# A change to a kernel

A Trainium2 kernel in raw Bass. Each change is traced through the code before it is run; then its result is given, and at the end why.

## The inputs

From the reference program:

~~~python
D_MODEL = 1024
BATCH = 1
SEQ = 256
DEPTH = 2
HEAD_DIM = 64
FOX_HEADS = 4
DIL_HEADS = 4
FOX_W = FOX_HEADS * HEAD_DIM
DIL_W = DIL_HEADS * HEAD_DIM
SSD_HEADS = 8
SSD_HEAD_DIM = 64
SSD_INNER = SSD_HEADS * SSD_HEAD_DIM
SSD_GROUPS = 2
SSD_HPG = SSD_HEADS // SSD_GROUPS
SSD_STATE = 128
SSD_CONV = 4
SSD_CHUNK = 128
SSD_CONV_CH = SSD_INNER + 2 * SSD_GROUPS * SSD_STATE
MIX_WIDTH = FOX_W + DIL_W + SSD_INNER
PROJ_SIZES = (FOX_W, FOX_W, FOX_W, FOX_HEADS, DIL_W, DIL_W, DIL_W, SSD_INNER, SSD_CONV_CH, SSD_HEADS)
IN_PROJ = sum(PROJ_SIZES)
Q_BLOCK = 128
DIL_CONFIGS = ((128, 1), (512, 4), (2048, 16))
ROPE_THETA = 500000.0
ROPE_DIM = HEAD_DIM // 4
MEM_LEN = 256
XA_HEADS = 4
XA_HEAD_DIM = D_MODEL // XA_HEADS
N_GROUPS = 4
EXPERTS_PER_GROUP = 8
N_EXPERTS = N_GROUPS * EXPERTS_PER_GROUP
TOP_K = 2
EXPERT_FF = 512
MOE_BLOCK = 128
EPS = 1e-6
kernel_name = "hybrid_fox_dilated_ssd_hmoe"
~~~

The reference program's inputs, by name, type and shape:

~~~text
x: float32 [1, 256, 1024]
mem: float32 [1, 256, 1024]
norm1_g: float32 [2, 1024]
w_in: float32 [2, 1024, 3084]
fox_fgate_b: float32 [2, 4]
fox_qn_g: float32 [2, 64]
fox_kn_g: float32 [2, 64]
dil_qn_g: float32 [2, 64]
dil_kn_g: float32 [2, 64]
ssd_conv_w: float32 [2, 4, 1024]
ssd_conv_b: float32 [2, 1024]
ssd_dt_bias: float32 [2, 8]
ssd_A_log: float32 [2, 8]
ssd_D: float32 [2, 8]
ssd_norm_g: float32 [2, 512]
w_out: float32 [2, 1024, 1024]
norm2_g: float32 [2, 1024]
mem_norm_g: float32 [2, 1024]
xa_wq: float32 [2, 1024, 1024]
xa_wkv: float32 [2, 1024, 2048]
xa_qn_g: float32 [2, 256]
xa_kn_g: float32 [2, 256]
xa_wo: float32 [2, 1024, 1024]
norm3_g: float32 [2, 1024]
router_wg: float32 [2, 1024, 4]
router_bg: float32 [2, 4]
router_we: float32 [2, 1024, 32]
router_be: float32 [2, 32]
exp_w1: float32 [2, 32, 1024, 512]
exp_w3: float32 [2, 32, 1024, 512]
exp_w2: float32 [2, 32, 512, 1024]
~~~

## The kernel

This version passes the check below. Parts that the changes do not touch are left out, as marked.

~~~python
from contextlib import ExitStack
import concourse.bass as bass
from concourse import mybir
F32 = mybir.dt.float32
I32 = mybir.dt.int32
ALU = mybir.AluOpType
ACT = mybir.ActivationFunctionType
AX = mybir.AxisListType
P = 128
DEPTH, S, D = 2, 256, 1024
NT = S // P
KC = D // P
# ... lines 13 to 16 left out
NE, FF = 32, 512
QUAD = 4
CAP = P // QUAD
NQ = NE // QUAD
NG, EPG = 4, 8
# ... lines 22 to 27 left out
for _n, _w in (("fox_qn_g", HD), ("fox_kn_g", HD), ("dil_qn_g", HD), ("dil_kn_g", HD), ("xa_qn_g", XD),
               ("xa_kn_g", XD), ("fox_fgate_b", NH), ("ssd_dt_bias", SH), ("ssd_A_log", SH), ("ssd_D", SH),
               ("router_bg", NG), ("router_be", NE)):
# ... lines 31 to 35 left out
for _n, _w in (("ident", P), ("tri", 3 * P), ("causal", 2 * P), ("dilated", 3 * P), ("cos", NT * 8),
               ("sin", NT * 8), ("slots", CAP), ("caps", 8), ("down", NE)):
# ... lines 38 to 46 left out
assert DENSE_TURNS * SLOTS == len(DENSE)
# ... lines 48 to 52 left out
def moe_slot(n, head):
    if head and n < SLOTS:
# ... lines 55 to 70 left out
def list_jobs():
# ... lines 72 to 101 left out
    return jobs + [("rank",), ("total",)]
NB = 8
def plan_banks():
    place, uses, n, held = {}, [0] * NB, 0, set()
    for job in list_jobs():
# ... lines 107 to 111 left out
        if job[0] == "y":
            held.add(b)
# ... lines 114 to 121 left out
V_STEPS, A_STEPS, G_STEPS = 97, 2, 19
# ... lines 123 to 127 left out
def trunk(nc, a, out):
    with ExitStack() as ctx:
        def sb(name, shape, dt=F32):
            return ctx.enter_context(nc.sbuf_tensor(name, shape, dt))
# ... lines 132 to 136 left out
        def at(s, l, n):
            return l * per_layer[s] + n
        ring = sb("ring", [P, SLOTS, UNIT])
        X = sb("X", [P, NT, D])
        H = sb("H", [P, NT, KC, P])
# ... lines 142 to 154 left out
        wr = sb("wr", [P, KC, NG + NE])
# ... lines 156 to 168 left out
        rg = sb("rg", [P, NT, 4, NG])
        passes = sb("passes", [P, 2])
        half = sb("half", [P, 16])
        passes_i = sb("passes_i", [P, DEPTH + 1], I32)
        over = sb("over", [P, 8])
        slot_no = sb("slot_no", [P, CAP])
        def view(buf, off, *shape):
            n = 1
            for x in shape:
                n *= x
            v = buf[:, off:off + n]
            if len(shape) == 1:
                return v
            names = "abcd"[:len(shape)]
            return v.rearrange(f"p ({' '.join(names)}) -> p {' '.join(names)}", **dict(zip(names, shape)))
# ... lines 184 to 199 left out
        mixT = H
# ... lines 201 to 208 left out
        lg = view(dqt_flat, 0, NT, NG + NE)
        first = view(dqt_flat, 128, NT, NE)
        em = view(dqt_flat, 192, NT, NE)
        oh = view(dqt_flat, 256, 2, NT, NE)
        gates = view(dqt_flat, 384, NT, NE)
        chosen = view(dqt_flat, 448, NT, NE)
        chosen_flat = view(dqt_flat, 448, NT * NE)
        rank = view(dqt_flat, 512, NT, NE)
# ... lines 217 to 224 left out
        XG = view(proj, 0, KC, P)
# ... lines 226 to 228 left out
        assert 1792 <= PROJ_HT - UNIT
# ... lines 230 to 233 left out
        def junk(k, t):
            if k == 0:
                return (YS, sq)[t]
            return H[:, t, :, :].rearrange("p a b -> p (a b)")
        def c_(name, *shape):
            o, w = CONST[name]
            return view(con, o, *(shape or (w,)))
# ... lines 241 to 243 left out
        def bc(ap, *shape):
            return ap.unsqueeze(len(ap.shape)).to_broadcast([P, *shape])
        ident, tri = c_("ident"), c_("tri")
        ones = tri[:, P:2 * P]
        bank = [ctx.enter_context(nc.psum_tensor(f"bank{b}", [P, 512], F32)) for b in range(NB)]
        B_GATH, B_SELT, B_UP, B_HIDT, B_DOWN, B_SCAT = (0, 1), 2, (3, 4), 5, (6, 7), (0, 1, 3, 4)
# ... lines 250 to 259 left out
        passes_known = sem("passes_known", 1)
        v_step = sem("v_step", V_STEPS)
# ... lines 262 to 292 left out
        g_shift, g_exp = sem("g_shift", 1), sem("g_exp", 1)
        e_shift, e_exp = sem("e_shift", 1), sem("e_exp", 1)
        chosen_ready = sem("chosen_ready", 1)
        units_used = sem("units_used")
        sel_ready, selg_ready = sem("sel_ready"), sem("selg_ready")
        gath_full, XG_ready = sem("gath_full"), sem("XG_ready")
        selt_full, SELT_ready = sem("selt_full"), sem("SELT_ready")
# ... lines 300 to 309 left out
        def bk(job):
            return bank[PLACE[job][0]]
        def full(job, l):
            b, k = PLACE[job]
            return bank_full[b], at(bank_full[b], l, k + 1)
# ... lines 315 to 322 left out
        def read(job):
            return bank_read[PLACE[job][0]]
        def alone(eng):
            eng.sem_inc(waits_passed, 1)
        def load_passes(eng, l):
            return eng.value_load(passes_i[0:1, bass.ds(l, 1)], min_val=0, max_val=8 * DEPTH)
        def moe_quads(eng, l, quad, head=None, new_pass=None):
            before = load_passes(eng, l)
            if head:
                head(0, before * NQ)
                alone(eng)
            with eng.Fori(1 if head else 0, NQ) as q:
                quad(q, before * NQ + q)
            eng.wait_ge(passes_known, at(passes_known, l, 2))
            alone(eng)
            more = eng.snap(load_passes(eng, l + 1) - before)
            with eng.If(more > 1):
                with eng.Fori(1, more) as ps:
                    if new_pass:
                        new_pass(before + ps)
                    with eng.Fori(0, NQ) as q:
                        quad(q, (before + ps) * NQ + q)
        def landed_by(n, slot, head, l, quads):
            a_layer = DENSE_TURNS - SHORT[slot]
            layers = l * a_layer + DENSE_TURNS if head else (l + 1) * a_layer
            return layers + quads * MOE_TURNS + sum(moe_slot(m, head) == slot for m in range(n + 1))
        block = ctx.enter_context(nc.Block())
        @block.sync
        def _(sp):
            for t in range(NT):
                sp.dma_start(X[:, t, :], a["x"][0, t * P:(t + 1) * P, :]).then_inc(x_in[t], 16)
            sp.dma_start(con[:, :], a["const"]).then_inc(const_in, 16)
            def dense(kind, i, l):
# ... lines 356 to 359 left out
                v = a[name][bass.ds(l, 1)].rearrange(rows, c=KC)
                return w, v[:, :, c0 + i * 512:c0 + i * 512 + w]
            with sp.Fori(0, DEPTH) as l:
                sp.wait_ge(passes_known, at(passes_known, l, 1))
                quads_before = sp.snap(load_passes(sp, l) * NQ)
                for n, (kind, i) in enumerate(DENSE):
# ... lines 366 to 368 left out
                    else:
                        sp.wait_ge(*full(last_use(DENSE[n - SLOTS]), l))
                        alone(sp)
                    w, src = dense(kind, i, l)
                    if kind == "fv":
                        place = ring_view(n % SLOTS, IN_COLS["fv"][1])
                        dt = a["w_in"][bass.ds(l, 1)].rearrange("a (p c) n -> p (a c) n", c=KC)[:, :, C_DT:C_DT + SH]
# ... lines 376 to 379 left out
                def quad(q, quads, head=False):
                    for n in HEAD_ORDER if head else range(MOE_UNITS):
                        name, i = ("exp_w1", "exp_w3", "exp_w2")[n // 4], n % 4
                        w = a[name][bass.ds(l, 1)].rearrange("a e k n -> (a e) k n")[bass.ds(q * QUAD, QUAD)]
                        if name == "exp_w2":
                            src = w.rearrange("e (p c) n -> p e c n", c=4)[:, :, i, :]
                        else:
                            src = w.rearrange("e (p c) n -> p e (c n)", c=KC)[:, :, i * 1024:(i + 1) * 1024]
                        slot = moe_slot(n, head)
                        if slot is None:
                            i = SPARE_UNITS.index(n)
                            sp.wait_ge(*full((("kv", 3, 1), ("ysT", NT - 1), ("xo", 1, XH - 1), ("router",))[i], l))
                            alone(sp)
                            sp.dma_start(spare[i].rearrange("p (e n) -> p e n", e=QUAD), src).then_inc(spare_in[i], 16)
                            continue
                        if head and n < SLOTS + SHIFT:
                            sp.wait_ge(*full(last_use(DENSE[len(DENSE) - SLOTS + slot]), l))
                            alone(sp)
                        elif head:
                            sp.wait_ge(units_used, quads * MOE_UNITS + MOE_UNITS + slot + 1)
                        else:
                            sp.wait_ge(units_used, quads * MOE_UNITS + SLOTS + n + 1)
                        sp.dma_start(ring[:, slot, :].rearrange("p (e n) -> p e n", e=QUAD), src
                                     ).then_inc(landed[slot], 16)
                moe_quads(sp, l, quad, head=lambda q, quads: quad(q, quads, head=True))
            tiles_added = sp.snap(load_passes(sp, DEPTH) * (NQ * NT))
            for t in range(NT):
                sp.wait_ge(x_added, tiles_added + t + 2 - NT)
                alone(sp)
                sp.dma_start(out[0, t * P:(t + 1) * P, :], X[:, t, :]).then_inc(x_out, 16)
            sp.wait_ge(x_out, 16 * NT)
        def small_loads(eng, l):
            def load(dst, src, done):
                eng.dma_start(dst, src).then_inc(done, 16)
            load(g_ch[:, :, :], a["gains"][bass.ds(l, 1)].rearrange("a p (i c) -> (a p) i c", c=KC), params_in)
            load(p_rows[:, :], a["chan"][bass.ds(l, 1)].rearrange("a k p -> (a k) p"), params_in)
            load(row[:, :], a["rows"][bass.ds(l, 1)].to_broadcast([P, ROWS_W]), params_in)
            load(wr[:, :, :], a["router"][bass.ds(l, 1)].rearrange("a p (c n) -> (a p) c n", c=KC), params_in)
# ... lines 418 to 420 left out
        def _(pool):
            nc.gpsimd.memset(half[:, :], -0.5).then_inc(half_set, 1)
            pool.wait_ge(half_set, 1)
            with pool.Fori(0, DEPTH) as l:
                steps = [0]
                def rsqrt(ap, n, ready, k, done):
                    pool.wait_ge(ready, at(ready, l, k))
                    alone(pool)
                    nc.gpsimd.tensor_scalar(ap, ap, 1.0 / n, EPS, ALU.mult, ALU.add).then_inc(g_step, 1)
                    steps[0] += 1
                    pool.wait_ge(g_step, at(g_step, l, steps[0]))
# ... lines 432 to 449 left out
                assert steps[0] == G_STEPS, ("G", steps)
        @block.scalar
        def _(act):
# ... lines 453 to 457 left out
            with act.Fori(0, DEPTH) as l:
                steps = [0]
                def link(ins):
                    steps[0] += 1
                    ins.then_inc(a_step, 1)
                    act.wait_ge(a_step, at(a_step, l, steps[0]))
                def copy_out(job, dst, src):
                    act.wait_ge(*full(job, l))
                    nc.scalar.copy(dst, src).then_inc(read(job), 1)
                def square_x(k, t):
                    nc.scalar.activation(junk(k, t), X[:, t, :], ACT.Square,
                                         accum_out=ss[:, 2 + t:3 + t]).then_inc(x_ss, 1)
                def norm_x(k, t):
                    act.wait_ge(x_rs, at(x_rs, l, NT * k + t + 1))
                    nc.scalar.activation(H[:, t], X[:, t, :].rearrange("p (q c) -> p c q", c=KC), ACT.Copy,
# ... lines 473 to 526 left out
                def take_kv(n, t):
# ... lines 528 to 530 left out
                    if n == 1:
                        act.wait_ge(*full(("kT", 0, t), l))
# ... lines 533 to 539 left out
                for k in range(len(HEADS) + 1):
                    if k < KC:
                        if k >= 2:
                            act.wait_ge(conv_gated, at(conv_gated, l, k - 1))
                        else:
                            act.wait_ge(*full(("fT", 1, 1), l))
# ... lines 546 to 567 left out
                for h in range(SH):
                    if h == 1:
                        for t in range(NT):
                            job = ("xsT", t)
                            act.wait_ge(*full(job, l))
                            nc.scalar.mul(XS[:, t, :], bk(job)[:, :], 0.5).then_inc(read(job), 1)
# ... lines 574 to 598 left out
                for j in range(len(CROSS) + 1):
                    if j < len(CROSS):
                        job = ("xs", *CROSS[j])
                        act.wait_ge(xmax, at(xmax, l, j + 1))
                        nc.scalar.activation(SCO[:, j % 2, 0, :], bk(job)[:, 0:S], ACT.Exp,
                                             bias=smax[:, j % 2, 0:1], scale=XD ** -0.5,
                                             accum_out=ssum[:, j % 2, 0:1]).then_inc(read(job), 1)
# ... lines 606 to 618 left out
                nc.scalar.activation(rg[:, :, 1, :], rg[:, :, 1, :], ACT.Exp).then_inc(g_exp, 1)
                act.wait_ge(e_shift, at(e_shift, l, 1))
                nc.scalar.activation(rt[:, :, 4:5], rt[:, :, 4:5], ACT.Exp).then_inc(e_exp, 1)
                assert steps[0] == A_STEPS, ("A", steps)
                act.wait_ge(passes_known, at(passes_known, l, 2))
# ... lines 624 to 626 left out
                def quad(q, quads):
                    act.wait_ge(selt_full, quads + 1)
                    nc.scalar.copy(SELT, bank[B_SELT][:, 0:S]).then_inc(SELT_ready, 1)
                    act.wait_ge(units_used, quads * MOE_UNITS + MOE_UNITS + 4)
                    nc.scalar.activation(SIGM, bank[B_UP[0]][:, :], ACT.Tanh, scale=0.5).then_inc(up_tanh, 1)
                    act.wait_ge(hidt_full, quads + 1)
                    nc.scalar.copy(HIDT, bank[B_HIDT][:, :].rearrange("p (c s) -> p c s", c=4)).then_inc(HIDT_ready, 1)
                    act.wait_ge(units_used, quads * MOE_UNITS + MOE_UNITS + 12)
                    for n in range(2):
                        last = nc.scalar.copy(YS[:, n * 512:(n + 1) * 512], bank[B_DOWN[n]][:, :])
                    last.then_inc(YS_ready, 1)
                def first_quad(q, quads):
                    quad(q, quads)
                    with act.If(l < DEPTH - 1):
                        load_mem(act)
                moe_quads(act, l, quad, head=first_quad)
        @block.vector
        def _(dve):
            v = nc.vector
            v.memset(passes[:, :], 0.0)
            v.memset(passes_i[:, :], 0).then_inc(passes_known, 1)
            for b in range(NB):
                dve.sem_inc(bank_read[b], 1)
            dve.sem_inc(vector_layer, 1)
            dve.sem_inc(x_added, 1)
            dve.sem_inc(units_used, MOE_UNITS)
            dve.wait_ge(const_in, 16)
            with dve.Fori(0, DEPTH) as l:
                steps = [0]
                def link(ins):
                    steps[0] += 1
                    ins.then_inc(v_step, 1)
                    dve.wait_ge(v_step, at(v_step, l, steps[0]))
                def gained(job, gain, dst):
                    dve.wait_ge(*full(job, l))
                    v.tensor_tensor(dst, bk(job)[:, :].rearrange("p (c s) -> p c s", c=4), bc(gain, 4, P), ALU.mult
                                    ).then_inc(read(job), 1)
                def copy4(job, dst):
                    dve.wait_ge(*full(job, l))
                    v.tensor_copy(dst, bk(job)[:, :].rearrange("p (c s) -> p c s", c=4)).then_inc(read(job), 1)
# ... lines 667 to 674 left out
                v.tensor_scalar(H[:, 1], X[:, 1, :].rearrange("p (q c) -> p c q", c=KC), ss[:, 3:4], None, ALU.mult
# ... lines 676 to 679 left out
                for t in range(NT):
                    dve.wait_ge(*copied(("in", "fv", t), l))
                    last = v.tensor_tensor(gate_in[:, t, :], pt[t][:, T_FF:T_FF + 12],
                                           view(row, ROWS["fox_fgate_b"][0], 12), ALU.add)
# ... lines 684 to 689 left out
                link(v.scalar_tensor_tensor(DTs[:, :, :], gate_in[:, :, NH:], 0.0, gate_e[:, :, NH:], ALU.max,
                                            ALU.add))
                dve.wait_ge(a_step, at(a_step, l, 1))
                v.scalar_tensor_tensor(DL[:, :, NH:], DTs[:, :, :], -1.0,
                                       negA[:, :].unsqueeze(1).to_broadcast([P, NT, SH]), ALU.mult, ALU.mult
                                       ).then_inc(DL_ready, 1)
                dve.wait_ge(*full(("params",), l))
                v.tensor_copy(p_ch[:, :], bk(("params",))[:, 0:44]).then_inc(read(("params",)), 1)
# ... lines 698 to 701 left out
                def sum_squares(i, buf):
                    for t in range(NT):
                        dve.wait_ge(fd_sq, at(fd_sq, l, NT * i + t + 1))
                        v.tensor_reduce(ssf[:, t, 8 * i:8 * i + 8], view(buf, 512 * t, 8, HD), AX.X, ALU.add
# ... lines 706 to 708 left out
                dve.wait_ge(*full(job, l))
# ... lines 710 to 713 left out
                v.tensor_scalar(FQ[:, :, NH:, HD], CUM[:, :, 0:NH], -HD ** 0.5, None, ALU.mult
                                ).then_inc(read(job), 1)
                for t in range(NT):
                    dve.wait_ge(fd_rs, at(fd_rs, l, t + 1))
                    link(v.tensor_tensor(FQ[:, t, :, 0:HD], view(pt[t], 0, 2 * NH, HD), bc(ssf[:, t, 0:8], 8, HD),
# ... lines 719 to 721 left out
                    v.tensor_tensor(fq, fq, gain.unsqueeze(2).to_broadcast([P, 2, NH, HD]), ALU.mult
                                    ).then_inc(FQ_ready, 1)
                def dilated_qk(t):
                    dve.wait_ge(fd_rs, at(fd_rs, l, NT + t + 1))
                    dq = view(pt[t], T_DQK, 2 * NH, HD)
                    link(v.tensor_tensor(dq, dq, bc(ssf[:, t, 8:16], 8, HD), ALU.mult))
                    d4 = view(pt[t], T_DQK, 2, NH, HD)
                    gain = view(row, ROWS["dil_qn_g"][0], 2, HD)
                    link(v.tensor_tensor(d4, d4, gain.unsqueeze(2).to_broadcast([P, 2, NH, HD]), ALU.mult))
                    cos = view(con, CONST["cos"][0] + 8 * t, 8).unsqueeze(1).to_broadcast([P, 8, 8])
                    sin = view(con, CONST["sin"][0] + 8 * t, 8).unsqueeze(1).to_broadcast([P, 8, 8])
# ... lines 733 to 737 left out
                    v.tensor_tensor(dq[:, :, 8:16], rope[:, 2], rope[:, 3], ALU.add).then_inc(DQ_ready, 1)
                def mask_scores(k):
                    fam = HEADS[k][0]
                    for t in range(NT):
                        w, job = (t + 1) * P, ("s", HEADS[k], t)
                        if fam == "fox":
                            mask = c_("causal")[:, S - w:S]
                        else:
                            mask = c_("dilated")[:, t * P:t * P + w]
                        dve.wait_ge(*full(job, l))
                        if k >= 2 and t == 0:
                            dve.wait_ge(*full(("pT", HEADS[k - 2]), l))
                        alone(dve)
                        v.tensor_tensor_reduce(out=SCO[:, k % 2, t, 0:w], in0=bk(job)[:, 0:w], in1=mask,
                                               scale=HD ** -0.5, scalar=-BIG, op0=ALU.add, op1=ALU.max,
                                               accum_out=smax[:, k % 2, t:t + 1]).then_inc(read(job), 1)
# ... lines 754 to 756 left out
                def normalize(p, total, done):
                    link(v.reciprocal(total, total))
                    v.tensor_scalar(p, p, total, None, ALU.mult).then_inc(done, 1)
                def conv(c):
                    dve.wait_ge(conv_tap, at(conv_tap, l, c + 1))
                    o = cv[:, c % 2, :]
                    for k in range(1, 4):
                        ins = v.scalar_tensor_tensor(o, xin[:, c, k:k + S], p_ch[:, 8 * k + c:8 * k + c + 1], o,
                                                     ALU.mult, ALU.add)
# ... lines 766 to 768 left out
                def gate(c):
                    dve.wait_ge(conv_tanh, at(conv_tanh, l, c + 1))
                    v.scalar_tensor_tensor(xc[:, c, :], sig[:, c % 2, :], 1.0, cv[:, c % 2, :], ALU.add, ALU.mult
# ... lines 772 to 798 left out
                def exponents(h):
# ... lines 800 to 802 left out
                    dve.wait_ge(*full(job, l))
                    v.tensor_scalar(Ls[:, h % 2, 0:S], bk(job)[:, 0:S], CUM[:, 0, NH + h:NH + h + 1], 0.0,
                                    ALU.subtract, ALU.min)
                    v.tensor_scalar(Ls[:, h % 2, S:], bk(job)[:, P:S], CUM[:, 1, NH + h:NH + h + 1], 0.0,
                                    ALU.subtract, ALU.min).then_inc(read(job), 1)
                exponents(0)
                for g in range(2):
                    job = ("cb", g)
                    dve.wait_ge(*full(job, l))
                    v.scalar_tensor_tensor(CB[:, g, :], bk(job)[:, 0:3 * P], 0.25, tri, ALU.mult, ALU.mult
                                           ).then_inc(read(job), 1)
# ... lines 814 to 825 left out
                for t in range(NT):
                    dve.wait_ge(*copied(("xsT", t), l))
                    link(v.tensor_tensor(view(Y[:, t, :], 0, SH, SP_), view(XS[:, t, :], 0, SH, SP_),
                                         bc(r_("ssd_D"), SH, SP_), ALU.mult))
                    dve.wait_ge(*full(("y", t), l))
                    v.tensor_tensor(Y[:, t, :], Y[:, t, :], bk(("y", t))[:, :], ALU.add).then_inc(read(("y", t)), 1)
                    dve.wait_ge(z_tanh, at(z_tanh, l, t + 1))
                    e = sq[:, t * SI:(t + 1) * SI]
                    link(v.scalar_tensor_tensor(e, e, 1.0, pt[t][:, T_Z:T_Z + SI], ALU.add, ALU.mult))
                    link(v.scalar_tensor_tensor(Y[:, t, :], e, 0.5, Y[:, t, :], ALU.mult, ALU.mult))
                    v.tensor_tensor_reduce(out=ve[:, :], in0=Y[:, t, :], in1=Y[:, t, :], scale=1.0, scalar=0.0,
                                           op0=ALU.mult, op1=ALU.add, accum_out=ss[:, 4 + t:5 + t]).then_inc(y_ss, 1)
# ... lines 838 to 842 left out
                def residual(name, n, t):
                    job = (name, n, t)
                    dve.wait_ge(*full(job, l))
                    x = X[:, t, n * 512:(n + 1) * 512]
                    v.tensor_tensor(x, x, bk(job)[:, :], ALU.add).then_inc(read(job), 1)
                    if n == 1:
                        dve.wait_ge(*copied((name, 0, t), l))
                        dve.wait_ge(*copied((name, 1, t), l))
                        dve.sem_inc(X_ready, 1)
# ... lines 852 to 866 left out
                for j in range(len(CROSS) + 1):
                    if j < len(CROSS):
                        job = ("xs", *CROSS[j])
                        dve.wait_ge(*full(job, l))
                        if j >= 2:
                            dve.wait_ge(*full(("xpT", *CROSS[j - 2]), l))
                        m = smax[:, j % 2, 0:1]
                        link(v.tensor_reduce(m, bk(job)[:, 0:S], AX.X, ALU.max))
# ... lines 875 to 885 left out
                my_gain = g3[:, bass.ds(l, 1), :].rearrange("p a c -> p (a c)")
                residual("out2", 0, 1)
                transposed_x("xT", my_gain, 0)
                residual("out2", 1, 1)
                transposed_x("xT", my_gain, 1)
                job = ("router",)
                dve.wait_ge(*full(job, l))
                dve.wait_ge(x_rs, at(x_rs, l, 3 * NT))
                bias, w = view(row, ROWS["router_bg"][0], NG + NE), NG + NE
                for t in range(NT):
                    last = v.scalar_tensor_tensor(lg[:, t, :], bk(job)[:, t * w:(t + 1) * w], ss[:, 2 + t:3 + t], bias,
                                                  ALU.mult, ALU.add)
                link(last)
                dve.sem_inc(read(job), 1)
                def select(q):
                    mine = rank[:, :, bass.ds(q * QUAD, QUAD)].unsqueeze(3).to_broadcast([P, NT, QUAD, CAP])
                    places = slot_no[:, :].unsqueeze(1).unsqueeze(1).to_broadcast([P, NT, QUAD, CAP])
                    return v.tensor_tensor(SEL, mine, places, ALU.is_equal)
                def first_max(src, n, top, hot):
                    tmp = first[:, :, 0:n]
                    link(v.tensor_reduce(top, src, AX.X, ALU.max))
                    for t in range(NT):
                        last = v.scalar_tensor_tensor(tmp[:, t], src[:, t], top[:, t], c_("down")[:, 0:n],
                                                      ALU.is_equal, ALU.mult)
                    link(last)
                    link(v.tensor_reduce(rt[:, :, 7:8], tmp, AX.X, ALU.max))
                    link(v.tensor_tensor(hot, tmp, rt[:, :, 7:8].to_broadcast([P, NT, n]), ALU.is_equal))
                gmax, m1, m2 = rt[:, :, 0:1], rt[:, :, 1:2], rt[:, :, 2:3]
                g_gate, e21, p1, p2 = rt[:, :, 3:4], rt[:, :, 4:5], rt[:, :, 5:6], rt[:, :, 6:7]
                first_max(lg[:, :, 0:NG], NG, gmax, rg[:, :, 0, :])
                v.tensor_tensor(rg[:, :, 1, :], lg[:, :, 0:NG], gmax.to_broadcast([P, NT, NG]), ALU.subtract
                                ).then_inc(g_shift, 1)
                link(v.tensor_scalar(rg[:, :, 2, :], rg[:, :, 0, :], 1.0, BIG, ALU.subtract, ALU.mult))
                link(v.tensor_tensor(em[:, :, :].rearrange("p t (g e) -> p t g e", g=NG),
                                     lg[:, :, NG:].rearrange("p t (g e) -> p t g e", g=NG),
                                     rg[:, :, 2, :].unsqueeze(3).to_broadcast([P, NT, NG, EPG]), ALU.add))
                first_max(em[:, :, :], NE, m1, oh[:, 0])
                link(v.scalar_tensor_tensor(em[:, :, :], oh[:, 0], -BIG, em[:, :, :], ALU.mult, ALU.add))
                first_max(em[:, :, :], NE, m2, oh[:, 1])
                v.tensor_tensor(e21, m2, m1, ALU.subtract).then_inc(e_shift, 1)
                v.tensor_tensor(chosen[:, :, :], oh[:, 0], oh[:, 1], ALU.add).then_inc(chosen_ready, 1)
                job = ("rank",)
                dve.wait_ge(*full(job, l))
                link(v.tensor_tensor(rank[:, :, :], chosen[:, :, :],
                                     bk(job)[:, 0:NT * NE].rearrange("p (t n) -> p t n", t=NT), ALU.mult))
                link(v.tensor_scalar(rank[:, :, :], rank[:, :, :], 1.0, None, ALU.subtract))
                link(v.tensor_copy(slot_no[:, :], c_("slots")))
# ... lines 933 to 973 stand in the diff
                    v.scalar_tensor_tensor(HID, SIGM.rearrange("p (q c) -> p c q", c=4), 0.5,
                                           bank[B_UP[1]][:, :].rearrange("p (q c) -> p c q", c=4), ALU.mult, ALU.mult
                                           ).then_inc(hid_ready, 1)
                    for i in range(4):
                        t, n = i // 2, i % 2
                        dve.wait_ge(scat_full, quads * 4 + i + 1)
                        x = X[:, t, n * 512:(n + 1) * 512]
                        last = v.tensor_tensor(x, x, bank[B_SCAT[i]][:, :], ALU.add)
                        if n == 1:
                            last.then_inc(x_added, 1)
                    dve.wait_ge(x_added, quads * NT + NT + 1)
                    assert n_steps[0] == V_MOE
# ... lines 986 to 992 stand in the diff
            def mm(dst, lhsT, rhs, start=True, stop=True):
                return nc.tensor.matmul(dst, lhsT, rhs, start=start, stop=stop)
            pe.wait_ge(const_in, 16)
            with pe.Fori(0, DEPTH) as l:
                pe.wait_ge(passes_known, at(passes_known, l, 1))
                moe_turns = load_passes(pe, l) * (NQ * MOE_TURNS)
                turn = [pe.snap(moe_turns + l * (DENSE_TURNS - short)) for short in range(2)]
                pe.wait_ge(vector_layer, at(vector_layer, l, 1))
                def transposes(job, srcs, last_wait=lambda eng: None):
                    pe.wait_ge(*free(job, l))
                    last_wait(pe)
                    for i, src in enumerate(srcs):
                        last = nc.tensor.transpose(bk(job)[0:src.shape[1], i * P:i * P + src.shape[0]], src,
                                                   ident[0:src.shape[0], 0:src.shape[0]])
                    last.then_inc(filled(job), 1)
                def arrived(unit):
                    n = DENSE.index(unit)
                    pe.wait_ge(landed[n % SLOTS], (turn[SHORT[n % SLOTS]] + n // SLOTS + 1) * 16)
                    if unit[0] == "fv":
                        pe.wait_ge(dt_in, at(dt_in, l, 16))
                    return ring_view(n % SLOTS, IN_COLS.get(unit[0], (0, 512))[1])
                def tile_job(job, unit, t, lhs):
                    w = arrived(unit)
                    pe.wait_ge(*free(job, l))
                    for c in range(KC):
                        last = mm(bk(job)[:, 0:w.shape[2]], lhs[:, t, c, :], w[:, c, :], start=c == 0, stop=c == KC - 1)
                    last.then_inc(filled(job), 1)
                def both_copied(name, t):
                    for i in range(2):
                        pe.wait_ge(*copied((name, t, i), l))
                def transpose_h(k, name, t):
                    pe.wait_ge(H_ready, at(H_ready, l, NT * k + (NT if k == 0 else t + 1)))
                    for i in range(2):
                        transposes((name, t, i), [H[:, t, 4 * i + j, :] for j in range(4)])
                for t in range(NT):
                    transpose_h(0, "hT1", t)
                for n in IN_FIRST:
                    for t in range(NT):
                        both_copied("hT1", t)
                        tile_job(("in", n, t), (n, 0), t, HT)
                pe.wait_ge(params_in, at(params_in, l, 16 * N_PARAMS))
# ... lines 1034 to 1041 left out
                mm(bk(job)[:, 0:12], tri[:, 0:P], DL[:, 0, :])
                mm(bk(job)[:, 12:24], ones, DL[:, 0, :], stop=False)
                mm(bk(job)[:, 12:24], tri[:, 0:P], DL[:, 1, :], start=False).then_inc(filled(job), 1)
                for i in range(4):
# ... lines 1046 to 1048 left out
                    for j in range(2):
                        c0 = (i % 2 * 2 + j) * P
                        for c in range(KC):
                            last = mm(bk(job)[:, j * S:(j + 1) * S], w[:, c, c0:c0 + P], HT[:, :, c, :],
# ... lines 1053 to 1064 left out
                def score(k):
                    fam, h = HEADS[k]
                    for t in range(NT):
# ... lines 1068 to 1074 left out
                        mm(bk(job)[:, 0:w], q, kk).then_inc(filled(job), 1)
                def spread(h):
                    job = ("L", h)
                    pe.wait_ge(*free(job, l))
                    d = [DL[:, t, NH + h:NH + h + 1].to_broadcast([P, P]) for t in range(NT)]
                    mm(bk(job)[:, 0:S], d[0], tri[:, 0:S], stop=False)
                    mm(bk(job)[:, P:S], d[1], tri[:, 0:P], start=False).then_inc(filled(job), 1)
                for k in range(len(HEADS) + 1):
# ... lines 1083 to 1106 left out
                    if k % 2 == 0:
                        job = ("o", HEADS[k - 1])
                        pe.wait_ge(*free(job, l))
                        for k2 in (k - 2, k - 1):
# ... lines 1111 to 1114 left out
                            mm(bk(job)[r, 0:S], pt[0][:, v0:v0 + HD], PT[:, k2 % 2, 0:S], stop=False)
                            last = mm(bk(job)[r, P:S], pt[1][:, v0:v0 + HD], PT[:, k2 % 2, S:3 * P], start=False)
# ... lines 1117 to 1120 left out
                for g in range(2):
                    job, Bg, Cg = ("cb", g), xc[:, 4 + g, :], xc[:, 6 + g, :]
                    pe.wait_ge(*free(job, l))
                    mm(bk(job)[:, 0:S], Bg[:, 0:P], Cg)
                    mm(bk(job)[:, S:3 * P], Bg[:, P:S], Cg[:, P:S]).then_inc(filled(job), 1)
# ... lines 1126 to 1128 left out
                for h in range(SH):
# ... lines 1130 to 1134 left out
                    y0 = mm(bk(("y", 0))[:, c], M[:, 0:P], XS[:, 0, c])
                    if h == SH - 1:
                        y0.then_inc(filled(("y", 0)), 1)
                    mm(bk(("y", 1))[:, c], M[:, P:S], XS[:, 0, c], stop=False)
                    y1 = mm(bk(("y", 1))[:, c], M[:, S:], XS[:, 1, c], start=False)
# ... lines 1140 to 1166 left out
                for j in range(len(CROSS) + 1):
                    if j < len(CROSS):
# ... lines 1169 to 1173 left out
                        for c in (2 * h, 2 * h + 1):
                            last = mm(bk(job)[:, 0:S], QT[:, t, c, :], KT[:, c, :], start=c == 2 * h,
# ... lines 1176 to 1195 left out
                    for i in range(2):
                        d0 = h * XD + i * P
                        for m in range(2):
                            last = mm(bk(job)[:, i * P:(i + 1) * P], VM[:, m, d0:d0 + P],
# ... lines 1200 to 1203 left out
                def transpose_x(t):
                    pe.wait_ge(X_ready, at(X_ready, l, NT + t + 1))
                    dealt = X[:, t, :].rearrange("p (q c) -> p c q", c=KC)
                    for i in range(2):
                        transposes(("xT", t, i), [dealt[:, 4 * i + j, :] for j in range(4)])
                def logits(t):
                    both_copied("xT", t)
                    w = NG + NE
                    for c in range(KC):
                        last = mm(bk(("router",))[:, t * w:(t + 1) * w], HT[:, t, c, :], wr[:, c, :],
                                  start=c == 0, stop=c == KC - 1)
                    return last
                tile_job(("out2", 0, 1), ("wo", 0), 1, mixT)
                transpose_x(0)
                tile_job(("out2", 1, 1), ("wo", 1), 1, mixT)
                pe.wait_ge(*free(("router",), l))
                logits(0)
                transpose_x(1)
                logits(1).then_inc(filled(("router",)), 1)
                job = ("rank",)
                pe.wait_ge(chosen_ready, at(chosen_ready, l, 1))
                pe.wait_ge(*free(job, l))
                mm(bk(job)[:, 0:NT * NE], tri[:, 0:P], chosen_flat, stop=False)
                mm(bk(job)[:, NE:NT * NE], ones, chosen[:, 0, :], start=False).then_inc(filled(job), 1)
                job = ("total",)
                pe.wait_ge(*free(job, l))
                for t in range(NT):
                    last = mm(bk(job)[:, 0:NE], ones, chosen[:, t, :], start=t == 0, stop=t == NT - 1)
                last.then_inc(filled(job), 1)
                pe.wait_ge(H_ready, at(H_ready, l, 3 * NT))
                alone(pe)
                def quad(q, quads, head=False):
                    def landed_unit(n):
                        slot = moe_slot(n, head)
                        if slot is None:
                            i = SPARE_UNITS.index(n)
                            pe.wait_ge(spare_in[i], at(spare_in[i], l, 16))
                            return spare[i].rearrange("p (e c n) -> p e c n", e=QUAD, n=512)
                        pe.wait_ge(landed[slot], landed_by(n, slot, head, l, quads) * 16)
                        return ring[:, slot, :].rearrange("p (e c n) -> p e c n", e=QUAD, n=512)
# ... lines 1244 to 1265 stand in the diff
                            for e in range(QUAD):
                                r = slice(CAP * e, CAP * (e + 1))
# ... lines 1268 to 1273 stand in the diff
                    last.then_inc(hidt_full, 1)
                    pe.wait_ge(HIDT_ready, quads + 1)
                    for n in range(4):
                        u = landed_unit(8 + n)
                        for c in range(2):
                            for e in range(QUAD):
                                r = slice(CAP * e, CAP * (e + 1))
                                last = mm(bank[B_DOWN[c]][r, :], HIDT[:, n, r], u[:, e, c, :],
                                          start=n == 0, stop=n == 3)
                        last.then_inc(units_used, 1)
                    pe.wait_ge(SELT_ready, quads + 1)
                    pe.wait_ge(YS_ready, quads + 1)
                    for i in range(4):
                        t, n = i // 2, i % 2
                        mm(bank[B_SCAT[i]][:, :], SELT[:, t * P:(t + 1) * P], YS[:, n * 512:(n + 1) * 512]
                           ).then_inc(scat_full, 1)
                moe_quads(pe, l, quad, head=lambda q, quads: quad(q, quads, head=True))
def constants():
    import numpy as np
    p = np.arange(P)[:, None]
    j = np.arange(P)[None, :]
    con = np.zeros((P, CONST_W), np.float32)
    def put(name, v):
        o, w = CONST[name]
        con[:, o:o + w] = v
    put("ident", p == j)
    tri = (p <= j).astype(np.float32)
    put("tri", np.concatenate([tri, np.ones((P, P)), tri], 1))
    put("causal", np.concatenate([np.zeros((P, P)), np.where(j <= p, 0.0, -BIG)], 1))
    dil = []
    for t in range(NT):
        d = (t * P + p) - np.arange((t + 1) * P)[None, :]
        m = sum(((d >= 0) & (d <= w) & (d % r == 0)).astype(np.float64) for w, r in ((128, 1), (512, 4), (2048, 16)))
        dil.append(np.where(m > 0, HD ** 0.5 * np.log(np.maximum(m, 1)), -BIG))
    put("dilated", np.concatenate(dil, 1))
    inv = np.power(np.float32(500000.0), -2.0 * np.arange(8, dtype=np.float32) / np.float32(16)).astype(np.float32)
    ang = np.arange(S, dtype=np.float32)[:, None] * inv[None, :]
    for name, f in (("cos", np.cos), ("sin", np.sin)):
        put(name, f(ang).astype(np.float32).reshape(NT, P, 8).transpose(1, 0, 2).reshape(P, NT * 8))
    put("slots", np.arange(CAP)[None, :])
    put("caps", (np.arange(8) * CAP)[None, :])
    put("down", (NE - np.arange(NE))[None, :])
# ... lines 1316 to 1341 left out
~~~

## The check

Each version is built for the chip and then run in the instruction-level simulator with its race detector on. The run must end, and the outputs must be finite and agree with the reference within bounds. A version can fail by a data race, a semaphore race, a deadlock, NaN or inf, wrong values, a read of memory that it has not written, or a refusal by the build. The simulator fills memory that was never written with NaN and refuses most reads of bytes that still belong to an earlier tile.

## Change 1, to the kernel above

~~~diff
--- before.py
+++ after.py
@@ -933,41 +933,44 @@
                 dve.sem_inc(places_set, 1)
                 select(0).then_inc(sel_ready, 1)
                 dve.sem_inc(read(("rank",)), 1)
-                dve.wait_ge(g_exp, at(g_exp, l, 1))
-                link(v.tensor_reduce(g_gate, rg[:, :, 1, :], AX.X, ALU.add))
-                dve.wait_ge(e_exp, at(e_exp, l, 1))
-                link(v.tensor_scalar(p1, e21, 1.0, None, ALU.add))
-                link(v.tensor_tensor(p1, p1, g_gate, ALU.mult))
-                link(v.reciprocal(p1, p1))
-                link(v.tensor_tensor(p2, p1, e21, ALU.mult))
-                link(v.tensor_tensor(gates[:, :, :], oh[:, 0], p1.to_broadcast([P, NT, NE]), ALU.mult))
-                link(v.tensor_tensor(em[:, :, :], oh[:, 1], p2.to_broadcast([P, NT, NE]), ALU.mult))
-                link(v.tensor_tensor(gates[:, :, :], gates[:, :, :], em[:, :, :], ALU.add))
-                job = ("total",)
-                dve.wait_ge(*full(job, l))
-                link(v.tensor_reduce(passes[:, 1:2], bk(job)[:, 0:NE], AX.X, ALU.max))
-                link(v.tensor_tensor(over[:, :], passes[:, 1:2].to_broadcast([P, 8]), c_("caps"), ALU.is_gt))
-                link(v.tensor_reduce(passes[:, 1:2], over[:, :], AX.X, ALU.add))
-                link(v.tensor_tensor(passes[:, 0:1], passes[:, 0:1], passes[:, 1:2], ALU.add))
-                v.tensor_copy(passes_i[:, bass.ds(l + 1, 1)], passes[:, 0:1]).then_inc(passes_known, 1)
-                dve.sem_inc(read(("total",)), 1)
-                assert steps[0] == V_STEPS, ("V", steps)
-                def quad(q, quads, selected=False):
+                def gates_and_passes():
+                    dve.wait_ge(g_exp, at(g_exp, l, 1))
+                    link(v.tensor_reduce(g_gate, rg[:, :, 1, :], AX.X, ALU.add))
+                    dve.wait_ge(e_exp, at(e_exp, l, 1))
+                    link(v.tensor_scalar(p1, e21, 1.0, None, ALU.add))
+                    link(v.tensor_tensor(p1, p1, g_gate, ALU.mult))
+                    link(v.reciprocal(p1, p1))
+                    link(v.tensor_tensor(p2, p1, e21, ALU.mult))
+                    link(v.tensor_tensor(gates[:, :, :], oh[:, 0], p1.to_broadcast([P, NT, NE]), ALU.mult))
+                    link(v.tensor_tensor(em[:, :, :], oh[:, 1], p2.to_broadcast([P, NT, NE]), ALU.mult))
+                    link(v.tensor_tensor(gates[:, :, :], gates[:, :, :], em[:, :, :], ALU.add))
+                    job = ("total",)
+                    dve.wait_ge(*full(job, l))
+                    link(v.tensor_reduce(passes[:, 1:2], bk(job)[:, 0:NE], AX.X, ALU.max))
+                    link(v.tensor_tensor(over[:, :], passes[:, 1:2].to_broadcast([P, 8]), c_("caps"), ALU.is_gt))
+                    link(v.tensor_reduce(passes[:, 1:2], over[:, :], AX.X, ALU.add))
+                    link(v.tensor_tensor(passes[:, 0:1], passes[:, 0:1], passes[:, 1:2], ALU.add))
+                    v.tensor_copy(passes_i[:, bass.ds(l + 1, 1)], passes[:, 0:1]).then_inc(passes_known, 1)
+                    dve.sem_inc(read(("total",)), 1)
+                    assert steps[0] == V_STEPS, ("V", steps)
+                def quad(q, quads, first=False):
                     n_steps = [0]
                     def step(ins):
                         n_steps[0] += 1
                         ins.then_inc(v_moe, 1)
                         dve.wait_ge(v_moe, quads * V_MOE + n_steps[0])
                     my_gates = gates[:, :, bass.ds(q * QUAD, QUAD)].unsqueeze(3).to_broadcast([P, NT, QUAD, CAP])
-                    if not selected:
+                    if not first:
                         select(q).then_inc(sel_ready, 1)
                     dve.wait_ge(sel_ready, quads + 1)
+                    for i in range(4):
+                        dve.wait_ge(gath_full, quads * 4 + i + 1)
+                        v.tensor_tensor(XG[:, 2 * i:2 * i + 2, :],
+                                        view(bank[B_GATH[i % 2]], i // 2 * 2 * P, 2, P),
+                                        bc(my_gain[:, 2 * i:2 * i + 2], 2, P), ALU.mult).then_inc(XG_ready, 1)
+                    if first:
+                        gates_and_passes()
                     v.tensor_tensor(SELG, SEL, my_gates, ALU.mult).then_inc(selg_ready, 1)
-                    for i in range(2):
-                        dve.wait_ge(gath_full, quads * 2 + i + 1)
-                        v.tensor_tensor(XG[:, 4 * i:4 * i + 4, :],
-                                        bank[B_GATH[i]][:, :].rearrange("p (c s) -> p c s", c=4),
-                                        bc(my_gain[:, 4 * i:4 * i + 4], 4, P), ALU.mult).then_inc(XG_ready, 1)
                     dve.wait_ge(up_tanh, quads + 1)
                     step(v.scalar_tensor_tensor(SIGM, SIGM, 1.0, bank[B_UP[0]][:, :], ALU.add, ALU.mult))
                     dve.wait_ge(units_used, quads * MOE_UNITS + MOE_UNITS + 8)
@@ -986,7 +989,7 @@
                 def new_pass(passes_before):
                     v.tensor_scalar(slot_no[:, :], slot_no[:, :], float(CAP), None, ALU.add).then_inc(places_set, 1)
                     dve.wait_ge(places_set, passes_before + 1)
-                moe_quads(dve, l, quad, head=lambda q, quads: quad(q, quads, selected=True), new_pass=new_pass)
+                moe_quads(dve, l, quad, head=lambda q, quads: quad(q, quads, first=True), new_pass=new_pass)
                 dve.sem_inc(vector_layer, 1)
         @block.tensor
         def _(pe):
@@ -1244,22 +1247,18 @@
                     pe.wait_ge(sel_ready, quads + 1)
                     sel = SEL.rearrange("p t e s -> p t (e s)")
                     selg = SELG.rearrange("p t e s -> p t (e s)")
-                    def gather(i):
-                        for j in range(4):
+                    def gather(piece):
+                        for c in range(2):
+                            col = (piece // 2 * 2 + c) * P
                             for t in range(NT):
-                                last = mm(bank[B_GATH[i]][:, j * P:(j + 1) * P], H[:, t, 4 * i + j, :], sel[:, t, :],
+                                last = mm(bank[B_GATH[piece % 2]][:, col:col + P], H[:, t, 2 * piece + c, :], sel[:, t, :],
                                           start=t == 0, stop=t == NT - 1)
                         last.then_inc(gath_full, 1)
                     gather(0)
+                    gather(1)
                     for n in range(8):
-                        if n == 1:
-                            gather(1)
-                            pe.wait_ge(selg_ready, quads + 1)
-                            for t in range(NT):
-                                last = nc.tensor.transpose(bank[B_SELT][:, t * P:(t + 1) * P], selg[:, t, :], ident)
-                            last.then_inc(selt_full, 1)
-                        if n in (0, 2):
-                            pe.wait_ge(XG_ready, quads * 2 + n // 2 + 1)
+                        if n < 4:
+                            pe.wait_ge(XG_ready, quads * 4 + n + 1)
                         u = landed_unit(n)
                         for c in range(2):
                             k = n % 4 * 2 + c
@@ -1268,6 +1267,13 @@
                                 last = mm(bank[B_UP[n // 4]][r, :], XG[:, k, r], u[:, e, c, :],
                                           start=k == 0, stop=k == KC - 1)
                         last.then_inc(units_used, 1)
+                        if n < 2:
+                            gather(n + 2)
+                        if n == 3:
+                            pe.wait_ge(selg_ready, quads + 1)
+                            for t in range(NT):
+                                last = nc.tensor.transpose(bank[B_SELT][:, t * P:(t + 1) * P], selg[:, t, :], ident)
+                            last.then_inc(selt_full, 1)
                     pe.wait_ge(hid_ready, quads + 1)
                     for j in range(4):
                         last = nc.tensor.transpose(bank[B_HIDT][:, j * P:(j + 1) * P], HID[:, j, :], ident)
~~~

### Trace

1. Hunks in order.
 - DVE, before the quads: `g_exp`/`e_exp` waits, gate arithmetic, the read of the `total` bank and the `passes_known` increment move into `gates_and_passes()`. The flag `selected` becomes `first`.
 - DVE `quad`: XG is filled in four pieces of two chunks, each incrementing `XG_ready`. Then, in the first quad, `gates_and_passes()` runs, then the SELG write. Touches banks 0 and 1, `gath_full` and XG.
 - DVE `moe_quads` call: keyword rename.
 - PE: `gather(piece)` writes 256 columns of bank `piece % 2`. Pieces 0 and 1 are issued first, and pieces 2 and 3 after units 0 and 1.
 - PE: `XG_ready` is awaited for n = 0..3. The SELG transposes into bank 2 move after unit 3.

2. Indices. Pieces 0, 1, 2, 3 use banks 0, 1, 0, 1 at columns 0, 0, 256, 256. PE writes `col = (piece // 2 * 2 + c) * P`, so piece 2 covers 256..511. DVE reads `view(bank[...], i // 2 * 2 * P, 2, P)`, which is offset 256 with 256 elements for i=2. H chunks `2 * piece + c` go to `XG[:, 2 * i:2 * i + 2, :]`, so piece 3 is chunks 6 and 7. Unit n uses `k = n % 4 * 2 + c`: unit 0 uses 0 and 1, unit 3 uses 6 and 7. The gain slice has two entries, broadcast to [P, 2, P]. Every shape agrees.

3. Counts. With quads=0, DVE waits `gath_full` 1, 2, 3, 4 and PE waits `XG_ready` 1, 2, 3, 4. With quads=5 both run 21..24, and with quads=7, 29..32. Each quad makes exactly four increments of each semaphore, from one engine each. Units 4..7 reuse all of XG, covered by the wait at n=3. No wait can be met by another quad's increment.

4. Does gather(2) overwrite bank 0 while piece 0 is being read? It follows unit 0, whose `pe.wait_ge(XG_ready, quads * 4 + n + 1)` requires the piece 0 multiply to be complete. gather(3) on bank 1 follows unit 1, which waits for piece 1. While DVE reads piece 1, PE writes banks 3 and 0. While DVE reads piece 2 in bank 0, PE writes banks 3 and 1. Piece 3 is read from bank 1 while PE writes bank 3 or waits. No bank has two engines in it at once.

5. Written bits. The Trainium skill's PSUM page says a first matmul clears bits over the whole bank in the quadrants it writes, leaving data. Each gather group closes (t=0 then t=1) before the next starts, so a later `start` damages no open sum. The open sums in bank 3 over units 0..3 are interrupted only by gathers in banks 0 and 1. The SELG transposes go to bank 2 after unit 3 has stopped the group. The sums are intact.

6. Waits against each other in the first quad. ACT has issued `g_exp` and `e_exp` before it waits for `passes_known`. DVE needs gathers 2 and 3; these need XG pieces 0 and 1 and units 0 and 1 landed. SP's head loads wait on dense jobs and `units_used`, never on this layer's pass count until after the head. After piece 3, DVE runs the gate arithmetic; `total` was issued by PE before the quad. Then `passes_known` rises, ACT proceeds, `selg_ready` rises, and PE leaves n=3. `units_used` for unit 3 is incremented before the `selg_ready` wait, and DVE raises `selg_ready` before it waits for `up_tanh`, so ACT's tanh is not held behind itself. ACT waits for `selt_full` first, which needs only SELG. No cycle.

7. Pass count. `moe_quads` on DVE loads `passes_i[0:1, l]`; the moved copy writes column l+1. `load_passes(eng, l + 1)` comes after `head(...)` and `passes_known` at (l, 2) on every engine. The wait is met inside the DVE head. ACT's left-out lines after its `passes_known` wait still start no earlier than the end of the gate arithmetic.

8. Builder checks and names. No `link` is added or dropped, so `steps[0]` still reaches 97 in the one Python call with `first=True`. `step` calls are unchanged. Does the parameter `first` hide the buffer `first`? Only inside `quad`. `first_max` reads the outer name and is not called there, and neither `select` nor `gates_and_passes` uses it. `job` is local in the new function. DVE reads one PSUM operand and one SBUF operand and writes fp32 to SBUF, which is legal.

9. SBUF across the moved block. XG is now written before `oh`, `em`, `rg` and `rt` are read. XG is `proj` 0..1023, while `oh`, `em` and `gates` lie in `dqt_flat` 192..447. `rank` and `gates`, in the same flat buffer, already had to survive every XG write of the later quads. The definition of `dqt_flat` is left out, but that use speaks for separate bytes. SP may refill ring slots before the gates are complete; it writes only `ring` slots of used units and, for the head's spare units, `spare[i]`. `my_gain` comes from `g3`, unchanged.

10. Reuse across quads. SEL, SELG and XG are rewritten only after DVE has waited for `scat_full`, which PE raises after its reads. The next gathers into banks 0 and 1 wait for `sel_ready`, issued after `dve.wait_ge(x_added, quads * NT + NT + 1)`, so the scatter adds have left banks 0, 1, 3 and 4. Gates are linked before SELG reads them.

11. What did the old order protect in PSUM? Formerly gather(1) on bank 1 and unit 0 on bank 3 came after an `XG_ready` that followed the `total` read. Now both precede `v.tensor_reduce(passes[:, 1:2], bk(job)[:, 0:NE], ...)`, and neither takes a `free` wait. Were `total` in bank 1 or 3, PE would overwrite it with nothing holding the write behind that read. Bank 0 was already written after `sel_ready` alone, so it was exposed before. Bank 4 and bank 2 are touched only after `selg_ready`, which follows the read; banks 5, 6 and 7 come later still. `rank` is read through `link` before `select(0)`. Router and `xT` reads are closed by `link` and `both_copied`.

12. The bank of `total` comes from `plan_banks`, whose deciding lines and job list are left out. The printed lines neither put it in bank 1 or 3 nor exclude that. This stays a possible fault, not a shown one.

13. Weighing. Indices, counts, bank alternation and the dependency chain all close. The riskiest new access is gather(2) into bank 0, closed by the `XG_ready` wait of unit 0. The residual risk is `total` lying in bank 1, which could give a wrong pass count, or in bank 3, which would be a data race. The forecast is a pass with that reservation.

Verdict before the run: it passes the check (chance of passing: 80 in 100).

### Result

The version passed the check.

## Why change 1 passed

A near version failed with a data race:

~~~text
PsumBankConflict: PSUM bank conflict (core 0): DVE READ(bank0) and the earlier PE WRITE(bank0) both use PSUM bank 0, partitions 0-31, and nothing orders them: the earlier instruction is PE instruction #652 and engine DVE is only synchronized with PE instructions through #648.
Prior Instruction I-3733 :  PE Matmult out=[dt.float32@bank0_set+384:[[512, 128], [1, 128]]] in=[dt.float32@proj_ht_set+1152:[[6168, 128], [1, 128]], dt.float32@H_set+1408:[[2048, 128], [1, 128]]] start_tensor_calc=False stop_tensor_calc=True tile_size=(128, 128) tile_position=(0, 0)  update:S[gath_full]++1
[cut]
~~~

From that version to this one:

~~~diff
--- before.py
+++ after.py
@@ -967,5 +967,5 @@
                         dve.wait_ge(gath_full, quads * 4 + i + 1)
                         v.tensor_tensor(XG[:, 2 * i:2 * i + 2, :],
-                                        view(bank[B_GATH[i // 2]], i % 2 * 2 * P, 2, P),
+                                        view(bank[B_GATH[i % 2]], i // 2 * 2 * P, 2, P),
                                         bc(my_gain[:, 2 * i:2 * i + 2], 2, P), ALU.mult).then_inc(XG_ready, 1)
                     if first:
@@ -1249,7 +1249,8 @@
                     selg = SELG.rearrange("p t e s -> p t (e s)")
                     def gather(piece):
-                        for k in (2 * piece, 2 * piece + 1):
+                        for c in range(2):
+                            col = (piece // 2 * 2 + c) * P
                             for t in range(NT):
-                                last = mm(bank[B_GATH[k // 4]][:, k % 4 * P:(k % 4 + 1) * P], H[:, t, k, :], sel[:, t, :],
+                                last = mm(bank[B_GATH[piece % 2]][:, col:col + P], H[:, t, 2 * piece + c, :], sel[:, t, :],
                                           start=t == 0, stop=t == NT - 1)
                         last.then_inc(gath_full, 1)
~~~

The weak place is the pair of gathers that PE issues together: `gather(0)` and `gather(1)` follow with no wait between them. DVE starts on piece 0 as soon as `gath_full` reaches `quads * 4 + 1`, while PE may still be writing piece 1. What keeps this right is `bank[B_GATH[piece % 2]]` on PE and `B_GATH[i % 2]` on DVE: piece 1 goes to bank 1 while piece 0 is read from bank 0. Bank 0 is next written by `gather(2)`, after unit 0's `XG_ready` wait. `gather(3)` follows unit 1's wait in the same way.

The near version used `k // 4` and `i // 2`, so pieces 0 and 1 shared bank 0 at columns 0..255 and 256..511. Its message names the write at `bank0_set+384` from `H_set+1408`, which is t=1, k=3 (1024 + 384): the last matmul of `gather(1)`, PE #652. DVE was synchronized only through #648, four matmuls earlier, the end of `gather(0)`. The DVE read is likely the piece 0 multiply; the message does not print it. Disjoint columns do not help: the message applies the rule per bank and partitions, and the Trainium skill's PSUM page says the same of bank and quadrant.

On a chip. No chip run of this version is shown, and a pass in the simulator leaves that open.

The trace in hindsight. The forecast was right. Step 2 set down the alternating banks and step 4 used them, but step 4 omitted the decisive pair, the piece 0 read beside `gather(1)`; step 13 ranked `gather(2)` riskiest instead. Step 6 is false in "which needs only SELG": the transposes raising `selt_full` stand after unit 3, so they also need four `XG_ready` increments of the quad and units 0..3 landed. The chain still has no cycle. Steps 11 and 12 rested on the left-out body of `plan_banks`; the pass shows no conflict over `total` in the simulated run. Step 9 rested on the unseen definition of `dqt_flat`, and the run reported no fault there.

To carry over. When a PSUM gather is cut into pieces issued ahead of their reader, pair each read with every PE write issued before the wait that covers that read, and compare banks and quadrants, not columns.
